# A change to a kernel

A Trainium2 kernel in Tile for eight cores. Each change is traced through the code before it is run; then its result is given, and at the end why.

## The inputs

From the reference program:

~~~python
D_MODEL = 1024
BATCH = 1
SEQ = 1024
DEPTH = 1
D_MIX = D_MODEL
D_POOL = D_MIX // 2
POOL_WINDOWS = (2, 4, 8, 16)
N_POOL_GROUPS = len(POOL_WINDOWS)
POOL_GROUP = D_POOL // N_POOL_GROUPS
HEAD_DIM = 64
D_ATTN = D_MIX - D_POOL
N_HEADS = D_ATTN // HEAD_DIM
N_KV_HEADS = 2
GQA_GROUP = N_HEADS // N_KV_HEADS
D_KV = N_KV_HEADS * HEAD_DIM
WINDOW = 128
BLOCK = 128
IN_WIDTHS = (D_POOL, D_POOL, D_ATTN, D_KV, D_KV, D_ATTN)
D_IN = sum(IN_WIDTHS)
EPS = 1e-6
NEG_INF = -1e30
kernel_name = "hybrid_pool_swa_sink_parallel_heads"
_drawn_inputs = setup_float32
def setup_float32(seed: int = 0) -> dict:
    key = jax.random.key(0)
    ks = jax.random.split(key, 9)
    x = jax.random.normal(ks[0], (BATCH, SEQ, D_MODEL), jnp.float32)
    w_in = jax.random.normal(ks[1], (DEPTH, D_MODEL, D_IN), jnp.float32) * D_MODEL ** -0.5
    pool_w = jax.random.normal(ks[2], (DEPTH, N_POOL_GROUPS, POOL_GROUP, POOL_GROUP), jnp.float32) * POOL_GROUP ** -0.5
    pool_scale = 1.0 + 0.1 * jax.random.normal(ks[3], (DEPTH, D_POOL), jnp.float32)
    attn_sinks = 0.5 * jax.random.normal(ks[4], (DEPTH, N_HEADS), jnp.float32)
    w_out = jax.random.normal(ks[5], (DEPTH, D_MIX, D_MODEL), jnp.float32) * D_MIX ** -0.5
    norm_pre = 1.0 + 0.1 * jax.random.normal(ks[6], (DEPTH, D_MODEL), jnp.float32)
    norm_post = 1.0 + 0.1 * jax.random.normal(ks[7], (DEPTH, D_MODEL), jnp.float32)
    return {"x": x, "w_in": w_in, "pool_w": pool_w, "pool_scale": pool_scale,
            "attn_sinks": attn_sinks, "w_out": w_out, "norm_pre": norm_pre, "norm_post": norm_post}
def setup_float32(seed=0):
    import zlib
    import numpy as np
    out = dict(_drawn_inputs(seed))
    spreads = {}
    factors = {'attn_sinks': 5.971}
    for name, (base, spread) in spreads.items():
        noise = np.random.default_rng([zlib.crc32(name.encode()), seed]).standard_normal(out[name].shape)
        drawn = base * np.exp(spread * noise) if base else spread * noise
        out[name] = __import__('jax').numpy.asarray(drawn.astype(out[name].dtype))
    for name, factor in factors.items():
        out[name] = (out[name] * factor).astype(out[name].dtype)
    return out
def setup_inputs():
    return {k: jnp.asarray(v).astype(jnp.bfloat16) for k, v in setup_float32(0).items()}
~~~

## The kernel

This version passes the check below. Lines that stand in the diff are not repeated here, as marked.

~~~python
import numpy as np
import ml_dtypes
import concourse.bass as bass
from concourse import mybir
from concourse.replica_groups import get_cc_xor_peer_info
BF = mybir.dt.bfloat16
F32 = mybir.dt.float32
# ... lines 8 to 55 stand in the diff
    wo = ins["w_out"][0].rearrange("(k p) c -> p k c", p=P)
    pw = ins["pool_w"][0].rearrange("g c d -> c g d")
    with (
        nc.allow_non_contiguous_dma(reason="small vectors"),
        tc.tile_pool(name="w", bufs=1) as wp,
        tc.tile_pool(name="ps", bufs=1, space=PSUM) as pp,
# ... lines 62 to 294 stand in the diff
                r = arm.logical % 8
# ... lines 296 to 302 stand in the diff
                        nc.sync.dma_start(out=out[0, q * P : (q + 1) * P, :], in_=gat[:, q, :])
                else:
                    peer = get_cc_xor_peer_info(arm.logical, r, node_id_4=arm.node_id_4)
                    cc.remote_dma(
                        gat[:, r, :], o_sb[:], remote_sem=cc.sems[r - 1],
                        pid=peer.peer_pid, routing_id=peer.peer_routing_id, dma_engine_mask=peer.peer_dma_mask,
                    )
~~~

## The check

Each version is built for the chip and then run in the instruction-level simulator with its race detector on. The run must end, and the outputs must be finite and agree with the reference within bounds. A version can fail by a data race, a semaphore race, a deadlock, NaN or inf, wrong values, a read of memory that it has not written, or a refusal by the build. The simulator fills memory that was never written with NaN and refuses most reads of bytes that still belong to an earlier tile. Tile gives a tile its slot at its first write; tiles of one tag take their slots in the order in which the code first writes them, while other ready work may be reordered; a deadlock over slots is found when the kernel is built.

## Change 1, to the kernel above

~~~diff
--- before.py
+++ after.py
@@ -8,48 +8,46 @@
 AF = mybir.ActivationFunctionType
 ALU = mybir.AluOpType
 PSUM = bass.MemoryType.PSUM
-POOL, SP = mybir.EngineType.Pool, mybir.EngineType.SP
+PE, ACT, DVE, POOL, SP = (
+    mybir.EngineType.PE,
+    mybir.EngineType.Activation,
+    mybir.EngineType.DVE,
+    mybir.EngineType.Pool,
+    mybir.EngineType.SP,
+)
 P = 128
 D = 1024
 KT = 8
 WINDOWS = (2, 4, 8, 16)
 EPS = 1e-6
 NEG = -1e30
-C_PC = 256
-NTAB = 256 + 4 * P
+NF = 4 + 8 + 1 + 64
 def input_shard_spec():
     return {}
 def _tables():
     i = np.arange(P)
-    tab = np.zeros((8, P, NTAB), np.float32)
-    pp = np.zeros((8, 32, 4 * P), np.float32)
-    f32 = np.zeros((P, 12), np.float32)
-    for r in range(8):
-        dist = i[:, None] + P - np.arange(2 * P)[None, :]
-        ok = (dist >= 0) & (dist < P)
-        if r == 0:
-            ok = ok & (np.arange(2 * P) >= P)[None, :]
-        tab[r, :, 0:256] = np.where(ok, -dist, NEG)
-        for j, w in enumerate(WINDOWS):
-            cnt = np.minimum(i + 1, w) if r == 0 else np.full(P, w)
-            band = ((i[:, None] <= i[None, :]) & (i[:, None] > i[None, :] - w)) / cnt[None, :]
-            tab[r, :, C_PC + j * P : C_PC + (j + 1) * P] = band - np.eye(P)
-            if r > 0:
-                prev = (i[:, None] - P > i[None, :] - w) / float(w)
-                pp[r, :, j * P : (j + 1) * P] = prev[96:128]
+    dist = i[:, None] + P - np.arange(2 * P)[None, :]
+    ok = (dist >= 0) & (dist < P)
+    ok0 = ok & (np.arange(2 * P) >= P)[None, :]
+    dm = np.stack([np.where(ok0 if r == 0 else ok, -dist, NEG) for r in range(8)])
+    f32 = np.zeros((8, P, NF), np.float32)
     for hd in range(8):
         slope = 2.0 ** -(hd + 1)
-        f32[:, 4 + hd] = slope
-        f32[64 * (hd % 2) : 64 * (hd % 2) + 64, hd // 2] = 0.125 / slope
-    return tab.astype(ml_dtypes.bfloat16), pp.astype(ml_dtypes.bfloat16), f32
+        f32[:, :, 4 + hd] = slope
+        f32[:, 64 * (hd % 2) : 64 * (hd % 2) + 64, hd // 2] = 0.125 / slope
+    f32[1:, :, 12] = 1.0
+    for j, w in enumerate(WINDOWS):
+        for r in range(8):
+            cnt = np.minimum(np.arange(16) + 1, w) if r == 0 else np.full(16, w)
+            f32[r, :, 13 + j * 16 : 13 + (j + 1) * 16] = (w / cnt)[None, :]
+    return dm.astype(ml_dtypes.bfloat16), f32
 def kernel(tc, ins, outs):
     nc = tc.nc
     x = ins["x"]
     out = outs[0]
-    tab_np, pp_np, f32_np = _tables()
+    dm_np, f32_np = _tables()
     t_id = nc.inline_tensor(np.eye(P, dtype=np.float32).astype(ml_dtypes.bfloat16), name="tab_id")
-    t_tab = nc.inline_tensor(tab_np, name="tab_tab")
-    t_pp = nc.inline_tensor(pp_np, name="tab_pp")
+    t_dm = nc.inline_tensor(dm_np, name="tab_dm")
     t_f32 = nc.inline_tensor(f32_np, name="tab_f32")
     xr = x[0]
     wi = ins["w_in"][0].rearrange("(k p) c -> p k c", p=P)
@@ -62,233 +60,344 @@
     ):
         def sb(shape, dt, name, **kw):
             return wp.tile(shape, dt, name=name, **kw)
+        def acc(shape, dt=F32):
+            return pp.tile(shape, dt, name="acc", bufs=4)
+        def tps(shape):
+            return pp.tile(shape, BF, name="tp", bufs=2)
+        def sc(shape):
+            return pp.tile(shape, F32, name="sc", bufs=2)
         ident = sb([P, P], BF, "ident")
-        vec = sb([12, P], BF, "vec")
-        gporow = sb([1, D], BF, "gporow")
+        rows = sb([1, 2 * D], BF, "rows")
+        psr = sb([4, P], BF, "psr")
         snk = sb([P, 8], BF, "snk")
-        f32 = sb([P, 12], F32, "f32")
-        nc.scalar.dma_start(out=ident[:], in_=t_id[:, :])
-        nc.scalar.dma_start(out=vec[0:8, :], in_=ins["norm_pre"][0].rearrange("(k p) -> k p", p=P))
-        nc.scalar.dma_start(out=vec[8:12, :], in_=ins["pool_scale"][0].rearrange("(k p) -> k p", p=P))
-        nc.gpsimd.dma_start(out=gporow[:], in_=ins["norm_post"][:, :])
-        nc.gpsimd.dma_start(out=snk[:], in_=ins["attn_sinks"][:, :].to_broadcast([P, 8]))
-        nc.gpsimd.dma_start(out=f32[:], in_=t_f32[:, :])
-        epsb = sb([P, 1], F32, "epsb")
-        scr = sb([P, 1], F32, "scr")
-        ones = sb([1, P], BF, "ones")
-        nc.vector.memset(epsb[:], EPS)
-        nc.vector.memset(ones[:], 1.0)
-        nc.scalar.activation(out=scr[:], in_=epsb[:], func=AF.Sqrt)
-        pid = nc.sync.partition_id()
         x2 = [sb([P, D], BF, f"x2_{b}") for b in range(2)]
-        nc.sync.dma_start(out=x2[1][:], in_=xr[bass.ds(pid * P, P), :])
-        nc.sync.dma_start(out=x2[0][:], in_=xr[bass.ds((pid + 7) % 8 * P, P), :])
+        ft = sb([P, NF], F32, "ft")
+        dm = sb([P, 256], BF, "dm")
         wkv = sb([P, KT, 256], BF, "wkv")
-        nc.sync.dma_start(out=wkv[:], in_=wi[:, :, 1536:1792])
         wq = [sb([P, KT, 256], BF, f"wq{i}") for i in range(2)]
-        for i in range(2):
-            nc.sync.dma_start(out=wq[i][:], in_=wi[:, :, 1024 + i * 256 : 1280 + i * 256])
-        tab = sb([P, NTAB], BF, "tab")
-        nc.sync.dma_start(out=tab[:], in_=t_tab[bass.ds(pid, 1), :, :].rearrange("o p c -> (o p) c"))
-        wu = [sb([P, 4, 512], BF, f"wu{i}") for i in range(2)]
-        for i in range(2):
-            nc.sync.dma_start(out=wu[i][:], in_=wi[:, 4 * i : 4 * i + 4, 0:512])
+        wu = [sb([P, KT, 256], BF, f"wu{i}") for i in range(2)]
+        wpg = [sb([P, KT, 256], BF, f"wpg{i}") for i in range(2)]
         wag = [sb([P, KT, 256], BF, f"wag{i}") for i in range(2)]
-        for i in range(2):
-            nc.sync.dma_start(out=wag[i][:], in_=wi[:, :, 1792 + i * 256 : 2048 + i * 256])
-        ppt = sb([P, 4 * P], BF, "ppt")
-        nc.sync.dma_start(out=ppt[96:128, :], in_=t_pp[bass.ds(pid, 1), :, :].rearrange("o p c -> (o p) c"))
         wgr = sb([P, 4, P], BF, "wgr")
-        nc.sync.dma_start(out=wgr[:], in_=pw)
-        wpg = [sb([P, KT, 256], BF, f"wpg{i}") for i in range(2)]
-        for i in range(2):
-            nc.sync.dma_start(out=wpg[i][:], in_=wi[:, :, 512 + i * 256 : 768 + i * 256])
         wos = [[sb([P, 4, 512], BF, f"wos{n}{kh}") for kh in range(2)] for n in range(2)]
-        for n in range(2):
-            for kh in range(2):
-                nc.sync.dma_start(out=wos[n][kh][:], in_=wo[:, kh * 4 : kh * 4 + 4, n * 512 : (n + 1) * 512])
-        vt = pp.tile([P, 12], BF, name="tp", bufs=2)
-        nc.tensor.transpose(out=vt[:], in_=vec[:], identity=ident[0:12, 0:12])
-        vcol = sb([P, 12], F32, "vcol")
-        nc.vector.tensor_copy(out=vcol[:], in_=vt[:])
-        gpo = sb([P, D], BF, "gpo")
-        for n in range(2):
-            gp_ = pp.tile([P, 512], F32, name="acc", bufs=4)
-            nc.tensor.matmul(gp_[:], lhsT=ones[:], rhs=gporow[:, n * 512 : (n + 1) * 512], start=True, stop=True)
-            nc.scalar.copy(out=gpo[:, n * 512 : (n + 1) * 512], in_=gp_[:])
-        nsk = sb([P, 8], F32, "nsk")
-        nc.vector.tensor_scalar(out=nsk[:], in0=snk[:], scalar1=-1.0, scalar2=None, op0=ALU.mult)
-        ss = sb([P, 2], F32, "ss")
-        sd = sb([P, 2], F32, "sd")
-        rstd = sb([P, 2], F32, "rstd")
-        junk = [sb([P, D], BF, f"junk{i}") for i in range(2)]
-        h2 = [sb([P, D], BF, f"h2_{b}") for b in range(2)]
-        nc.scalar.activation(out=junk[0][:], in_=x2[1][:], func=AF.Square, accum_out=ss[:, 1:2])
-        nc.vector.tensor_tensor_reduce(
-            out=junk[1][:], in0=x2[0][:], in1=x2[0][:], scale=1.0, scalar=0.0, op0=ALU.mult, op1=ALU.add,
-            accum_out=ss[:, 0:1],
-        )
-        nc.scalar.activation(out=sd[:], in_=ss[:], func=AF.Sqrt, scale=1.0 / D, bias=epsb[:])
-        nc.scalar.activation(out=scr[:], in_=sd[:, 0:1], func=AF.Tanh)
-        nc.vector.reciprocal(out=rstd[:], in_=sd[:])
-        hT = sb([P, KT, 256], BF, "hT")
-        for b in range(2):
-            nc.vector.tensor_scalar(out=h2[b][:], in0=x2[b][:], scalar1=rstd[:, b : b + 1], scalar2=None, op0=ALU.mult)
-        for k in range(KT):
-            tp = pp.tile([P, 256], BF, name="tp", bufs=2)
-            for b in range(2):
-                nc.tensor.transpose(out=tp[:, b * P : (b + 1) * P], in_=h2[b][:, k * P : (k + 1) * P], identity=ident[:])
-            if k % 2 == 0:
-                nc.vector.tensor_scalar(out=hT[:, k, :], in0=tp[:], scalar1=vcol[:, k : k + 1], scalar2=None, op0=ALU.mult)
-            else:
-                nc.scalar.activation(out=hT[:, k, :], in_=tp[:], func=AF.Copy, scale=vcol[:, k : k + 1])
-        kp = pp.tile([P, 256], F32, name="acc", bufs=4)
-        for k in range(KT):
-            nc.tensor.matmul(kp[:], lhsT=wkv[:, k, 0:P], rhs=hT[:, k, :], start=k == 0, stop=k == KT - 1)
-        kd = [sb([P, 256], BF, f"kd{i}") for i in range(2)]
-        nc.vector.tensor_copy(out=kd[0][0:64, :], in_=kp[0:64, :])
-        nc.scalar.copy(out=kd[0][64:128, :], in_=kp[0:64, :])
-        nc.vector.tensor_copy(out=kd[1][0:64, :], in_=kp[64:128, :])
-        nc.scalar.copy(out=kd[1][64:128, :], in_=kp[64:128, :])
-        vp = pp.tile([P, 2, P], F32, name="acc", bufs=4)
-        for b in range(2):
+        with tc.manual_schedule(engines={PE, ACT, DVE, POOL, SP}):
+            nc.scalar.dma_start(out=rows[:, 0:D], in_=ins["norm_pre"][:, :])
+            nc.scalar.dma_start(out=ident[:], in_=t_id[:, :])
+            nc.scalar.dma_start(out=rows[:, D : 2 * D], in_=ins["norm_post"][:, :])
+            nc.gpsimd.dma_start(out=psr[:], in_=ins["pool_scale"][0].rearrange("(k p) -> k p", p=P))
+            nc.gpsimd.dma_start(out=snk[:], in_=ins["attn_sinks"][:, :].to_broadcast([P, 8]))
+            pid = nc.sync.partition_id()
+            nc.sync.dma_start(out=x2[1][:], in_=xr[bass.ds(pid * P, P), :])
+            nc.sync.dma_start(out=x2[0][:], in_=xr[bass.ds((pid + 7) % 8 * P, P), :])
+            nc.sync.dma_start(out=ft[:], in_=t_f32[bass.ds(pid, 1), :, :].rearrange("o p c -> (o p) c"))
+            nc.sync.dma_start(out=wkv[:], in_=wi[:, :, 1536:1792])
+            nc.sync.dma_start(out=wq[0][:], in_=wi[:, :, 1024:1280])
+            nc.sync.dma_start(out=dm[:], in_=t_dm[bass.ds(pid, 1), :, :].rearrange("o p c -> (o p) c"))
+            nc.sync.dma_start(out=wq[1][:], in_=wi[:, :, 1280:1536])
+            for i in range(2):
+                nc.sync.dma_start(out=wu[i][:], in_=wi[:, :, i * 256 : i * 256 + 256])
+            for i in range(2):
+                nc.sync.dma_start(out=wpg[i][:], in_=wi[:, :, 512 + i * 256 : 768 + i * 256])
+            nc.sync.dma_start(out=wgr[:], in_=pw)
+            for i in range(2):
+                nc.sync.dma_start(out=wag[i][:], in_=wi[:, :, 1792 + i * 256 : 2048 + i * 256])
+            for n in range(2):
+                for kh in range(2):
+                    nc.sync.dma_start(out=wos[n][kh][:], in_=wo[:, kh * 4 : kh * 4 + 4, n * 512 : (n + 1) * 512])
+            epsb = sb([P, 1], F32, "epsb")
+            scr = sb([P, 1], F32, "scr")
+            ones = sb([1, P], BF, "ones")
+            wz = sb([P, 512], BF, "wz")
+            nc.vector.memset(wz[:], 0.0)
+            nc.vector.memset(epsb[:], EPS)
+            nc.vector.memset(ones[:], 1.0)
+            nc.scalar.activation(out=scr[:], in_=epsb[:], func=AF.Sqrt)
+            def warm(n):
+                for _ in range(n):
+                    wt = sc([P, 512])
+                    nc.tensor.matmul(wt[:], lhsT=wz[:, 0:P], rhs=wz[:], start=True, stop=True)
+            warm(5)
+            gpre = sb([P, D], BF, "gpre")
+            gpo = sb([P, D], BF, "gpo")
+            for n in range(2):
+                gp_ = acc([P, 512])
+                nc.tensor.matmul(gp_[:], lhsT=ones[:], rhs=rows[:, n * 512 : (n + 1) * 512], start=True, stop=True)
+                nc.vector.tensor_copy(out=gpre[:, n * 512 : (n + 1) * 512], in_=gp_[:])
+            gpp = []
+            for n in range(2):
+                gp_ = acc([P, 512])
+                nc.tensor.matmul(gp_[:], lhsT=ones[:], rhs=rows[:, D + n * 512 : D + (n + 1) * 512], start=True, stop=True)
+                gpp.append(gp_)
+            warm(6)
+            ss = sb([P, 2], F32, "ss")
+            sd = sb([P, 2], F32, "sd")
+            rstd = sb([P, 2], F32, "rstd")
+            rz = sb([P, 1], F32, "rz")
+            junk = [sb([P, D], BF, f"junk{i}") for i in range(2)]
+            xg = [sb([P, D], BF, f"xg{b}") for b in range(2)]
+            h2 = [sb([P, D], BF, f"h2_{b}") for b in range(2)]
+            hT = sb([P, KT, 256], BF, "hT")
+            for b in (1, 0):
+                nc.scalar.activation(out=junk[b][:], in_=x2[b][:], func=AF.Square, accum_out=ss[:, b : b + 1])
+                nc.scalar.activation(out=sd[:, b : b + 1], in_=ss[:, b : b + 1], func=AF.Sqrt, scale=1.0 / D, bias=epsb[:])
+                nc.vector.tensor_tensor(out=xg[b][:], in0=x2[b][:], in1=gpre[:], op=ALU.mult)
+            nc.scalar.activation(out=scr[:], in_=sd[:, 0:1], func=AF.Tanh)
+            for b in (1, 0):
+                nc.vector.reciprocal(out=rstd[:, b : b + 1], in_=sd[:, b : b + 1])
+                s_ = rstd[:, 1:2]
+                if b == 0:
+                    nc.vector.tensor_tensor(out=rz[:], in0=rstd[:, 0:1], in1=ft[:, 12:13], op=ALU.mult)
+                    s_ = rz[:]
+                tp = [tps([P, 4, P]) for _ in range(2)]
+                for n in range(2):
+                    sl = slice(n * 512, n * 512 + 512)
+                    nc.vector.tensor_scalar(out=h2[b][:, sl], in0=xg[b][:, sl], scalar1=s_, scalar2=None, op0=ALU.mult)
+                    for k in range(4):
+                        nc.tensor.transpose(
+                            out=tp[n][:, k, :], in_=h2[b][:, n * 512 + k * P : n * 512 + (k + 1) * P], identity=ident[:]
+                        )
+                nc.vector.tensor_copy(out=hT[:, 0:4, b * P : (b + 1) * P], in_=tp[0][:])
+                if b == 1:
+                    nc.vector.tensor_copy(out=hT[:, 4:8, b * P : (b + 1) * P], in_=tp[1][:])
+                else:
+                    nc.scalar.copy(out=hT[:, 4:8, b * P : (b + 1) * P], in_=tp[1][:])
+            nsk = sb([P, 8], F32, "nsk")
+            nc.vector.tensor_scalar(out=nsk[:], in0=snk[:], scalar1=-1.0, scalar2=None, op0=ALU.mult)
+            kde = [[sb([P, 256], BF, f"kd{g}{e}") for e in range(2)] for g in range(2)]
+            qT = [sb([P, P], BF, f"qT{t}") for t in range(4)]
+            s_sb = sb([P, 8, 256], F32, "s_sb")
+            prob = [sb([P, 256], BF, f"prob{i}") for i in range(8)]
+            mx = sb([P, 8], F32, "mx")
+            nm = sb([P, 8], F32, "nm")
+            se = sb([P, 8], F32, "se")
+            sx = sb([P, 8], F32, "sx")
+            rs = sb([P, 8], F32, "rs")
+            rinv = sb([P, 8], F32, "rinv")
+            kp = acc([P, 256])
             for k in range(KT):
-                nc.tensor.matmul(
-                    vp[:, b, :], lhsT=hT[:, k, b * P : (b + 1) * P], rhs=wkv[:, k, P:256], start=k == 0, stop=k == KT - 1
-                )
-        vh = sb([P, 2, P], BF, "vh")
-        nc.scalar.activation(out=vh[:], in_=vp[:], func=AF.Copy, scale=0.5)
-        qT = sb([P, 4, P], BF, "qT")
-        s_sb = sb([P, 8, 256], F32, "s_sb")
-        prob = sb([P, 8, 256], BF, "prob")
-        mx = sb([P, 8], F32, "mx")
-        nm = sb([P, 8], F32, "nm")
-        se = sb([P, 8], F32, "se")
-        sx = sb([P, 8], F32, "sx")
-        rs = sb([P, 8], F32, "rs")
-        rinv = sb([P, 8], F32, "rinv")
-        for g in range(2):
-            gs = slice(4 * g, 4 * g + 4)
-            for t in (2 * g, 2 * g + 1):
-                qp = pp.tile([P, P], F32, name="acc", bufs=4)
+                nc.tensor.matmul(kp[:], lhsT=wkv[:, k, 0:P], rhs=hT[:, k, :], start=k == 0, stop=k == KT - 1)
+            nc.vector.tensor_copy(out=kde[0][0][0:64, :], in_=kp[0:64, :])
+            nc.scalar.copy(out=kde[0][1][64:128, :], in_=kp[0:64, :])
+            def q_tile(t):
+                qp = acc([P, P])
                 for k in range(KT):
                     nc.tensor.matmul(
-                        qp[:], lhsT=wq[g][:, k, (t % 2) * P : (t % 2 + 1) * P], rhs=hT[:, k, P:256],
+                        qp[:], lhsT=wq[t // 2][:, k, (t % 2) * P : (t % 2 + 1) * P], rhs=hT[:, k, P:256],
                         start=k == 0, stop=k == KT - 1,
                     )
                 if t % 2 == 0:
-                    nc.vector.tensor_scalar(out=qT[:, t, :], in0=qp[:], scalar1=f32[:, t : t + 1], scalar2=None, op0=ALU.mult)
+                    nc.vector.tensor_scalar(out=qT[t][:], in0=qp[:], scalar1=ft[:, t : t + 1], scalar2=None, op0=ALU.mult)
                 else:
-                    nc.scalar.activation(out=qT[:, t, :], in_=qp[:], func=AF.Copy, scale=f32[:, t : t + 1])
-            for t in (2 * g, 2 * g + 1):
-                sp = pp.tile([P, 2, 256], F32, name="sc", bufs=2)
+                    nc.scalar.activation(out=qT[t][:], in_=qp[:], func=AF.Copy, scale=ft[:, t : t + 1])
+            def score(t):
+                sp = sc([P, 2, 256])
                 for e in range(2):
                     hd = 2 * t + e
                     eh = slice(64 * e, 64 * e + 64)
-                    nc.tensor.matmul(sp[:, e, :], lhsT=qT[eh, t, :], rhs=kd[g][eh, :], start=True, stop=True)
+                    nc.tensor.matmul(sp[:, e, :], lhsT=qT[t][eh, :], rhs=kde[t // 2][e][eh, :], start=True, stop=True)
+                for e in range(2):
+                    hd = 2 * t + e
                     nc.vector.tensor_tensor_reduce(
-                        out=s_sb[:, hd, :], in0=sp[:, e, :], in1=tab[:, 0:256], scale=f32[:, 4 + hd : 5 + hd],
+                        out=s_sb[:, hd, :], in0=sp[:, e, :], in1=dm[:], scale=ft[:, 4 + hd : 5 + hd],
                         scalar=-3.0e38, op0=ALU.add, op1=ALU.max, accum_out=mx[:, hd : hd + 1],
                     )
-            nc.vector.scalar_tensor_tensor(
-                out=nm[:, gs], in0=mx[:, gs], scalar=-1.0, in1=nsk[:, gs], op0=ALU.mult, op1=ALU.min
-            )
-            nc.vector.tensor_tensor(out=se[:, gs], in0=nm[:, gs], in1=nsk[:, gs], op=ALU.subtract)
-            for hd in range(4 * g, 4 * g + 4):
-                nc.scalar.activation(
-                    out=prob[:, hd, :], in_=s_sb[:, hd, :], func=AF.Exp, bias=nm[:, hd : hd + 1],
-                    accum_out=rs[:, hd : hd + 1],
-                )
-            nc.scalar.activation(out=sx[:, gs], in_=se[:, gs], func=AF.Exp)
-            nc.vector.tensor_tensor(out=rs[:, gs], in0=rs[:, gs], in1=sx[:, gs], op=ALU.add)
-            nc.vector.reciprocal(out=rinv[:, gs], in_=rs[:, gs])
-        ub = [sb([P, 512], BF, f"u{b}") for b in range(2)]
-        ups = [pp.tile([P, 512], F32, name="acc", bufs=4) for _ in range(2)]
-        for i in range(2):
+            def softmax_a(t):
+                ts_ = slice(2 * t, 2 * t + 2)
+                nc.vector.scalar_tensor_tensor(
+                    out=nm[:, ts_], in0=mx[:, ts_], scalar=-1.0, in1=nsk[:, ts_], op0=ALU.mult, op1=ALU.min
+                )
+                for hd in range(2 * t, 2 * t + 2):
+                    nc.scalar.activation(
+                        out=prob[hd][:], in_=s_sb[:, hd, :], func=AF.Exp, bias=nm[:, hd : hd + 1],
+                        accum_out=rs[:, hd : hd + 1],
+                    )
+            def softmax_b(g):
+                gs = slice(4 * g, 4 * g + 4)
+                nc.vector.tensor_tensor(out=se[:, gs], in0=nm[:, gs], in1=nsk[:, gs], op=ALU.subtract)
+                nc.scalar.activation(out=sx[:, gs], in_=se[:, gs], func=AF.Exp)
+            def softmax_c(g):
+                gs = slice(4 * g, 4 * g + 4)
+                nc.vector.tensor_tensor(out=rs[:, gs], in0=rs[:, gs], in1=sx[:, gs], op=ALU.add)
+                nc.vector.reciprocal(out=rinv[:, gs], in_=rs[:, gs])
+            q_tile(0)
+            q_tile(1)
+            nc.vector.tensor_copy(out=kde[1][0][0:64, :], in_=kp[64:128, :])
+            nc.scalar.copy(out=kde[1][1][64:128, :], in_=kp[64:128, :])
+            score(0)
+            score(1)
+            vp = acc([P, 2, P])
             for b in range(2):
-                for k in range(4 * i, 4 * i + 4):
-                    nc.tensor.matmul(
-                        ups[b][:], lhsT=hT[:, k, b * P : (b + 1) * P], rhs=wu[i][:, k % 4, :],
-                        start=k == 0, stop=k == KT - 1,
-                    )
-        nc.scalar.copy(out=ub[0][96:128, :], in_=ups[0][96:128, :])
-        nc.vector.tensor_copy(out=ub[1][:], in_=ups[1][:])
-        an = sb([P, 8, 64], BF, "an")
-        for g in range(2):
-            pt = pp.tile([P, 4, 2, P], BF, name="tp", bufs=2)
-            pT = sb([P, 4, 2, P], BF, "pT", bufs=2)
-            for j in range(4):
-                for c in range(2):
-                    nc.tensor.transpose(out=pt[:, j, c, :], in_=prob[:, 4 * g + j, c * P : (c + 1) * P], identity=ident[:])
-            nc.vector.tensor_copy(out=pT[:, 0:2], in_=pt[:, 0:2])
-            nc.scalar.copy(out=pT[:, 2:4], in_=pt[:, 2:4])
-            op = pp.tile([P, 4, 64], F32, name="sc", bufs=2)
-            for j in range(4):
-                for c in range(2):
-                    nc.tensor.matmul(
-                        op[:, j, :], lhsT=pT[:, j, c, :], rhs=vh[:, c, g * 64 : g * 64 + 64], start=c == 0, stop=c == 1
-                    )
-            nc.vector.tensor_tensor(
-                out=an[:, 4 * g : 4 * g + 4, :], in0=op[:],
-                in1=rinv[:, 4 * g : 4 * g + 4].unsqueeze(2).to_broadcast([P, 4, 64]), op=ALU.mult,
-            )
-        plp = pp.tile([P, 4, P], F32, name="acc", bufs=4)
-        for j in range(4):
-            js = slice(j * P, (j + 1) * P)
-            nc.tensor.matmul(plp[:, j, :], lhsT=ub[1][:, js], rhs=tab[:, C_PC + j * P : C_PC + (j + 1) * P], start=True, stop=False)
-            nc.tensor.matmul(plp[:, j, :], lhsT=ub[0][96:128, js], rhs=ppt[96:128, js], start=False, stop=True, tile_position=(96, 0))
-        pld = sb([P, 4, P], BF, "pld")
-        nc.scalar.activation(out=pld[:], in_=plp[:], func=AF.Copy, scale=0.5)
-        def gate(w, nm_):
-            sg = sb([P, 4, P], BF, "sg_" + nm_)
-            th = sb([P, 4, P], F32, "th_" + nm_)
-            gp = pp.tile([P, 4, P], F32, name="acc", bufs=4)
-            for t in range(4):
                 for k in range(KT):
                     nc.tensor.matmul(
-                        gp[:, t, :], lhsT=w[t // 2][:, k, (t % 2) * P : (t % 2 + 1) * P], rhs=hT[:, k, P:256],
+                        vp[:, b, :], lhsT=hT[:, k, b * P : (b + 1) * P], rhs=wkv[:, k, P:256],
                         start=k == 0, stop=k == KT - 1,
                     )
-            nc.scalar.activation(out=th[:], in_=gp[:], func=AF.Tanh, scale=0.5)
-            nc.vector.scalar_tensor_tensor(out=sg[:], in0=th[:], scalar=1.0, in1=gp[:], op0=ALU.add, op1=ALU.mult)
-            return sg
-        mixa = sb([P, 4, P], BF, "mixa")
-        mixp = sb([P, 4, P], BF, "mixp")
-        sg_a = gate(wag, "a")
-        at = pp.tile([P, 4, P], BF, name="tp", bufs=2)
-        for t in range(4):
-            nc.tensor.transpose(out=at[:, t, :], in_=an[:].rearrange("p h d -> p (h d)")[:, t * P : (t + 1) * P], identity=ident[:])
-        nc.vector.tensor_tensor(out=mixa[:], in0=at[:], in1=sg_a[:], op=ALU.mult)
-        mp = pp.tile([P, 4, P], F32, name="acc", bufs=4)
-        for j in range(4):
-            nc.tensor.matmul(mp[:, j, :], lhsT=wgr[:, j, :], rhs=pld[:, j, :], start=True, stop=True)
-        mps = sb([P, 4, P], F32, "mps")
-        for j in range(4):
-            nc.vector.tensor_scalar(out=mps[:, j, :], in0=mp[:, j, :], scalar1=vcol[:, 8 + j : 9 + j], scalar2=None, op0=ALU.mult)
-        sg_p = gate(wpg, "p")
-        nc.scalar.activation(out=scr[:], in_=epsb[:], func=AF.Sqrt)
-        nc.vector.tensor_tensor(out=mixp[:], in0=mps[:], in1=sg_p[:], op=ALU.mult)
-        yps = [pp.tile([P, 512], F32, name="acc", bufs=4) for _ in range(2)]
-        s2 = sb([P, 2], F32, "s2")
-        yg = [sb([P, 512], F32, f"yg{n}") for n in range(2)]
-        for n in range(2):
-            for k in range(KT):
-                lhsT = mixp[:, k, :] if k < 4 else mixa[:, k - 4, :]
-                nc.tensor.matmul(yps[n][:], lhsT=lhsT, rhs=wos[n][k // 4][:, k % 4, :], start=k == 0, stop=k == KT - 1)
-            nc.scalar.activation(out=junk[n][:, 0:512], in_=yps[n][:], func=AF.Square, accum_out=s2[:, n : n + 1])
-            nc.vector.tensor_tensor(out=yg[n][:], in0=yps[n][:], in1=gpo[:, n * 512 : (n + 1) * 512], op=ALU.mult)
-        m2 = sb([P, 1], F32, "m2")
-        d2 = sb([P, 1], F32, "d2")
-        r2 = sb([P, 1], F32, "r2")
-        nc.vector.tensor_tensor(out=m2[:], in0=s2[:, 0:1], in1=s2[:, 1:2], op=ALU.add)
-        nc.scalar.activation(out=d2[:], in_=m2[:], func=AF.Sqrt, scale=1.0 / D, bias=epsb[:])
-        nc.vector.reciprocal(out=r2[:], in_=d2[:])
-        o_sb = sb([P, D], BF, "o_sb")
-        for n in range(2):
-            sl = slice(n * 512, (n + 1) * 512)
-            nc.vector.scalar_tensor_tensor(
-                out=o_sb[:, sl], in0=yg[n][:], scalar=r2[:], in1=x2[1][:, sl], op0=ALU.mult, op1=ALU.add
+            vh = sb([P, 2, P], BF, "vh")
+            nc.scalar.activation(out=vh[:], in_=vp[:], func=AF.Copy, scale=0.5)
+            softmax_a(0)
+            q_tile(2)
+            q_tile(3)
+            softmax_a(1)
+            softmax_b(0)
+            score(2)
+            score(3)
+            us = sb([P, 4, 144], F32, "us")
+            for i in range(2):
+                up = acc([P, 2, 144])
+                for j in range(2):
+                    for k in range(KT):
+                        nc.tensor.matmul(
+                            up[:, j, :], lhsT=wu[i][:, k, j * P : (j + 1) * P], rhs=hT[:, k, 112:256],
+                            start=k == 0, stop=k == KT - 1,
+                        )
+                nc.scalar.copy(out=us[:, 2 * i : 2 * i + 2, :], in_=up[:])
+            softmax_a(2)
+            softmax_c(0)
+            softmax_a(3)
+            softmax_b(1)
+            l1 = sb([P, 4, 143], F32, "l1")
+            l2 = sb([P, 4, 141], F32, "l2")
+            l3 = sb([P, 137], F32, "l3")
+            sw = sb([P, 4, P], F32, "sw")
+            pld = sb([P, 4, P], BF, "pld")
+            def gadd(out_, a_, b_):
+                nc.gpsimd.tensor_tensor(out=out_, in0=a_, in1=b_, op=ALU.add)
+            gadd(sw[:, 0, :], us[:, 0, 16:144], us[:, 0, 15:143])
+            gadd(l1[:, 1:4, :], us[:, 1:4, 1:144], us[:, 1:4, 0:143])
+            gadd(sw[:, 1, :], l1[:, 1, 15:143], l1[:, 1, 13:141])
+            gadd(l2[:, 2:4, :], l1[:, 2:4, 2:143], l1[:, 2:4, 0:141])
+            gadd(sw[:, 2, :], l2[:, 2, 13:141], l2[:, 2, 9:137])
+            gadd(l3[:], l2[:, 3, 4:141], l2[:, 3, 0:137])
+            gadd(sw[:, 3, :], l3[:, 9:137], l3[:, 1:129])
+            nc.gpsimd.tensor_tensor(
+                out=sw[:, :, 0:16], in0=sw[:, :, 0:16], in1=ft[:, 13:77].rearrange("p (j i) -> p j i", j=4), op=ALU.mult
             )
+            for j, w in enumerate(WINDOWS):
+                nc.gpsimd.scalar_tensor_tensor(
+                    out=pld[:, j, :], in0=sw[:, j, :], scalar=1.0 / w, in1=us[:, j, 16:144], op0=ALU.mult, op1=ALU.subtract
+                )
+            an = sb([P, 8, 64], BF, "an")
+            def pv(g):
+                pT = []
+                for a in range(2):
+                    pt = tps([P, 2, 2, P])
+                    t_ = sb([P, 2, 2, P], BF, f"pT{a}", bufs=2)
+                    for j in range(2):
+                        for c in range(2):
+                            nc.tensor.transpose(
+                                out=pt[:, j, c, :], in_=prob[4 * g + 2 * a + j][:, c * P : (c + 1) * P], identity=ident[:]
+                            )
+                    if a == 0:
+                        nc.vector.tensor_copy(out=t_[:], in_=pt[:])
+                    else:
+                        nc.scalar.copy(out=t_[:], in_=pt[:])
+                    pT.append(t_)
+                return pT
+            def pv2(g, pT):
+                op = sc([P, 4, 64])
+                for j in range(4):
+                    for c in range(2):
+                        nc.tensor.matmul(
+                            op[:, j, :], lhsT=pT[j // 2][:, j % 2, c, :], rhs=vh[:, c, g * 64 : g * 64 + 64],
+                            start=c == 0, stop=c == 1,
+                        )
+                nc.vector.tensor_tensor(
+                    out=an[:, 4 * g : 4 * g + 4, :], in0=op[:],
+                    in1=rinv[:, 4 * g : 4 * g + 4].unsqueeze(2).to_broadcast([P, 4, 64]), op=ALU.mult,
+                )
+            def gate_mm(gp, w, ts_):
+                for t in ts_:
+                    for k in range(KT):
+                        nc.tensor.matmul(
+                            gp[:, t, :], lhsT=w[t // 2][:, k, (t % 2) * P : (t % 2 + 1) * P], rhs=hT[:, k, P:256],
+                            start=k == 0, stop=k == KT - 1,
+                        )
+            def gate_act(gp, nm_):
+                sg = sb([P, 4, P], BF, "sg_" + nm_)
+                th = sb([P, 4, P], F32, "th_" + nm_)
+                nc.scalar.activation(out=th[:], in_=gp[:], func=AF.Tanh, scale=0.5)
+                nc.vector.scalar_tensor_tensor(out=sg[:], in0=th[:], scalar=1.0, in1=gp[:], op0=ALU.add, op1=ALU.mult)
+                return sg, th
+            mixa = sb([P, 4, P], BF, "mixa")
+            mixp = sb([P, 4, P], BF, "mixp")
+            gpm = acc([P, 4, P])
+            gate_mm(gpm, wpg, (0, 1))
+            pT0 = pv(0)
+            gate_mm(gpm, wpg, (2, 3))
+            pv2(0, pT0)
+            sg_p, _ = gate_act(gpm, "p")
+            for n in range(2):
+                nc.scalar.copy(out=gpo[:, n * 512 : (n + 1) * 512], in_=gpp[n][:])
+            softmax_c(1)
+            pT1 = pv(1)
+            vt = tps([P, 4])
+            nc.tensor.transpose(out=vt[:], in_=psr[:], identity=ident[0:4, 0:4])
+            psc = sb([P, 4], F32, "psc")
+            nc.vector.tensor_scalar(out=psc[:], in0=vt[:], scalar1=0.5, scalar2=None, op0=ALU.mult)
+            gam = acc([P, 4, P])
+            gate_mm(gam, wag, (0, 1))
+            pv2(1, pT1)
+            mp = acc([P, 4, P])
+            for j in range(4):
+                nc.tensor.matmul(mp[:, j, :], lhsT=wgr[:, j, :], rhs=pld[:, j, :], start=True, stop=True)
+            for j in range(4):
+                nc.vector.scalar_tensor_tensor(
+                    out=mixp[:, j, :], in0=mp[:, j, :], scalar=psc[:, j : j + 1], in1=sg_p[:, j, :],
+                    op0=ALU.mult, op1=ALU.mult,
+                )
+            gate_mm(gam, wag, (2, 3))
+            at = tps([P, 4, P])
+            for t in range(4):
+                nc.tensor.transpose(
+                    out=at[:, t, :], in_=an[:].rearrange("p h d -> p (h d)")[:, t * P : (t + 1) * P], identity=ident[:]
+                )
+            sg_a, th_a = gate_act(gam, "a")
+            nc.scalar.activation(out=scr[:], in_=th_a[:, 0, 0:1], func=AF.Sqrt, scale=0.0, bias=epsb[:])
+            nc.vector.tensor_tensor(out=mixa[:], in0=at[:], in1=sg_a[:], op=ALU.mult)
+            segs = [(0, 512), (512, 256), (768, 256)]
+            yps = [acc([P, 512]), acc([P, 256]), acc([P, 256])]
+            s2 = sb([P, 3], F32, "s2")
+            yg = [sb([P, w], F32, f"yg{i}") for i, (o, w) in enumerate(segs)]
+            def ymm(i, kh):
+                o, w = segs[i]
+                n = o // 512
+                for k in range(4 * kh, 4 * kh + 4):
+                    lhsT = mixp[:, k, :] if k < 4 else mixa[:, k - 4, :]
+                    nc.tensor.matmul(
+                        yps[i][:], lhsT=lhsT, rhs=wos[n][kh][:, k % 4, o - 512 * n : o - 512 * n + w],
+                        start=k == 0, stop=k == KT - 1,
+                    )
+            def ysq(i):
+                o, w = segs[i]
+                nc.scalar.activation(out=junk[0][:, o : o + w], in_=yps[i][:], func=AF.Square, accum_out=s2[:, i : i + 1])
+            def ygm(i):
+                o, w = segs[i]
+                nc.vector.tensor_tensor(out=yg[i][:], in0=yps[i][:], in1=gpo[:, o : o + w], op=ALU.mult)
+            m2 = sb([P, 1], F32, "m2")
+            m3 = sb([P, 1], F32, "m3")
+            d2 = sb([P, 1], F32, "d2")
+            r2 = sb([P, 1], F32, "r2")
+            ymm(0, 0)
+            ymm(0, 1)
+            ysq(0)
+            ygm(0)
+            ymm(1, 0)
+            ymm(2, 0)
+            ymm(1, 1)
+            ysq(1)
+            ymm(2, 1)
+            ysq(2)
+            nc.vector.tensor_tensor(out=m2[:], in0=s2[:, 0:1], in1=s2[:, 1:2], op=ALU.add)
+            ygm(1)
+            nc.vector.tensor_tensor(out=m3[:], in0=m2[:], in1=s2[:, 2:3], op=ALU.add)
+            nc.scalar.activation(out=d2[:], in_=m3[:], func=AF.Sqrt, scale=1.0 / D, bias=epsb[:])
+            ygm(2)
+            nc.vector.reciprocal(out=r2[:], in_=d2[:])
+            o_sb = sb([P, D], BF, "o_sb")
+            for i, (o, w) in enumerate(segs):
+                nc.vector.scalar_tensor_tensor(
+                    out=o_sb[:, o : o + w], in0=yg[i][:], scalar=r2[:], in1=x2[1][:, o : o + w], op0=ALU.mult, op1=ALU.add
+                )
         gat = sb([P, 8, D], BF, "gat")
         with tc.collective(replica_groups=[list(range(8))], shared_outs=[gat[:]], sems=7, stream="g") as cc:
             for arm in tc.SwitchCoreId([POOL, SP], n=256):
@@ -296,7 +405,7 @@
                 if r == 0:
                     cc.wait_entry_barrier(synchronizes=[gat[:]])
                     nc.sync.dma_start(out=out[0, 0:P, :], in_=o_sb[:])
-                    for q in range(1, 8):
+                    for q in (1, 2, 4, 5, 6, 3, 7):
                         src = get_cc_xor_peer_info(arm.logical ^ q, q, node_id_4=arm.node_id_4)
                         cnt = bin(src.peer_dma_mask).count("1")
                         cc.wait_inc(cc.sems[q - 1], cnt, acquire=[gat[:, q, :]])
~~~

### Trace

1. The diff in order.
 - Header and `_tables`: the band tables go. `dm` [8,128,256] bf16 and an f32 table of 77 columns come in (slopes, a halo flag at column 12, 64 edge factors).
 - Pools: helpers `acc` (4 slots), `tps` (2) and `sc` (2), which together take 8 banks.
 - `tc.manual_schedule` over all engines, reordered loads, and `warm` matmuls into `sc`.
 - Norm: `gpre` broadcast, `xg`, per-block `h2`, and `rz` for the halo.
 - Attention: `kde[g][e]`, `q_tile`, `score` with its `e` loop split in two, and softmax in pieces.
 - Pool: GpSimd window sums over `us` replace the band matmuls.
 - Tail: gates reordered, `yps` in three segments, and collective waits in order 1,2,4,5,6,3,7.

2. Do the `acc` slots lock up in program order? `gpre` takes two tiles, and DVE copies free them. `gpp[0]` and `gpp[1]` hold two slots until the late `nc.scalar.copy(out=gpo...)`. That leaves two. `kp` takes one and q0 the other. q1 needs q0's slot, which DVE frees with `qT[0]`; that instruction stands on DVE before the `kde[1][0]` copy and needs nothing later. Slots come from a free pool, so q1 need not have `gpp`'s slot. `vp`, q2, q3 and the two `up` tiles then rotate through two slots, each freed by an earlier evacuation. `gpm` is freed by `gate_act`; after the `gpo` copies there are four slots for `gam`, `mp` and three `yps`. The third `yps` tile follows the release of `mp` or `gam`, whose readers do not depend on `ymm`. No cycle appears.

3. `tp`: block 1 uses two tiles, and both `hT` copies stand on DVE before block 0's `h2`, so block 0's transposes get slots. `pv(0)` and `pv(1)` use two each, and `vt` waits for the copy of `pt` a=0. `sc`: the warm tiles have only PE accesses; score 2 and score 3 reuse the banks that the reductions of score 0 and score 1 free. Closed.

4. Do the in-order engines cross each other? DVE runs qT0, kde[1][0], four reductions, nm0, qT2, nm1, se0, then four reductions. ACT runs kde[0][1], qT1, kde[1][1], vh, two exps, qT3, two exps, sx, and the `us` copies. PE runs q0, q1, scores 0 and 1, vp, q2, q3, scores 2 and 3, up. Each consumer's producer stands earlier on its own queue, with no backward dependence.

5. Pool arithmetic. Token t sits at `us` index 16+t. `l1[15+t]+l1[13+t]` covers 13+t to 16+t, which is w=4. `l2[13+t]+l2[9+t]` covers 9+t to 16+t, w=8. `l3[9+t]+l3[1+t]` covers 1+t to 16+t, w=16. Lengths are 143, 141 and 137, and every slice lies inside. On core 0 the flag is 0, so `rz` zeroes the halo block; the factor w/cnt times 1/w gives 1/cnt. The 0.5 formerly on `pld` is now on `psc`. All GpSimd operands are SBUF, and its elementwise work stays within each core's partitions.

6. Reads before writes: `kde[g][0]` is written on 0:64 and `kde[g][1]` on 64:128, and `kde[t // 2][e][eh, :]` reads just those halves. `l1[:, 0]` and `l2[:, 0:2]` are never read. `rows` is filled by two DMAs before its uses. `ft` and `dm` are loaded. Column 12 and columns 13:77 agree with `NF` = 77.

7. Accumulation groups: `gam` columns 0 and 1 finish before 2 and 3 start, and a start flag clears bits, not data, so finished sums stay. `ymm` interleaves segments 1 and 2, but each is its own tile, padded to a bank.

8. `score`, t=0. `sp = sc([P, 2, 256])` is 2 × 256 × 4 = 2048 bytes, exactly one bank. The first new loop issues e=0: `lhsT=qT[t][eh, :]` on partitions 0:64, into columns 0:256. Then e=1 issues at once, on partitions 64:128, into columns 256:512. K is 64 in both, so they lie in different, disjoint row tiles of the array: rows 0–63 and rows 64–127. Their outputs cover all four quadrants of the same bank.

9. What orders the two writes? Before the change, `tensor_tensor_reduce` on `sp[:, 0, :]` stood between the matmuls. It read the same bank from DVE, so the same-bank tracking across engines made the e=1 matmul wait for that read, which itself waited for the e=0 matmul. The split moves both reductions into a second `for e in range(2):` after both matmuls, and that chain is gone. Between two PE instructions only queue order remains.

10. Is queue order enough? The Trainium skill's tensor-engine page says matmuls in different row groups run concurrently, with starts about 4 ns apart, though they complete in order. Its PSUM page says different row tiles may not access one bank at the same time, that software must synchronise them, and that such writes raise `PSUM_COLLISION`, measured at four or more fp32 columns per matmul. Here each has 256 columns. Disjoint columns do not help, because the collision is per bank and quadrant. Separate `kde` tiles separate the SBUF operands, not the bank. It recurs for t=1, 2 and 3.

11. Does any other place pair row tiles? `mp`, `op`, `gam` and `yps` use K=128; the K=1 broadcasts go to separate tiles; `vt` with K=4 is alone in its bank. Only `score` does.

12. Tail: the waits keep index q with `cc.sems[q - 1]` and `gat[:, q, :]`; only their order changes, so each semaphore still has its own waiter and count. The sender is untouched.

13. Weighing: slots, schedule, pool sums and waits close. The open place is the pair of row-tile matmuls in `score`, adjacent on PE in every trip and writing one bank with only queue order between them. The forecast is a PSUM bank conflict at the first `score(0)`. What remains uncertain is whether the simulator overlaps such a pair.

Verdict before the run: it fails with a data race (chance of passing: 30 in 100).

### Result

The version was refused by the build.

~~~text
ValueError: I-425: Engine Pool is invalid for TensorScalarPtr instruction. Must be DVE. A scalar_tensor_tensor runs only on the Vector engine (DVE), and the compiler refuses the program. Use nc.vector.scalar_tensor_tensor
~~~

## Trying a fix

The message names the instruction TensorScalarPtr on engine Pool and says that `scalar_tensor_tensor` runs only on DVE. The one line that issues it on Pool is `nc.gpsimd.scalar_tensor_tensor(`, in the loop that writes `pld[:, j, :]` as `sw` times 1/w minus `us`. The change added that line with the window sums, and the loop emits it four times; the refusal is over the engine, before any value or order matters. Every other Pool compute line is `nc.gpsimd.tensor_tensor`, in `gadd` and in the edge-factor product, which the message does not name. A repair has to supply the same arithmetic in instructions that their engine accepts. Moving this one instruction to `nc.vector` does so, and the shifted sums stay on Pool, as the change intended.

~~~diff
--- before.py
+++ after.py
@@ -274,5 +274,5 @@
             )
             for j, w in enumerate(WINDOWS):
-                nc.gpsimd.scalar_tensor_tensor(
+                nc.vector.scalar_tensor_tensor(
                     out=pld[:, j, :], in0=sw[:, j, :], scalar=1.0 / w, in1=us[:, j, 16:144], op0=ALU.mult, op1=ALU.subtract
                 )
~~~

No Pool `scalar_tensor_tensor` remains. DVE now waits for the Pool sums before the `pv(0)` copy; those sums need only `ft` and the ACT copies of `us`, behind earlier PE work, so no cycle arises, and no tile or slot is added. Both inputs start at partition 0. The refusal may have hidden the pair of row-tile matmuls into one bank in `score`, which this patch leaves alone; that is the main risk to the run. Chance of passing: 62 in 100.

The patched version failed with a data race.

~~~text
concourse.bass_interp.WorkerRaceCondition: Worker process crashed during simulation: 1 (exit code 1), 2 (exit code 1), 3 (exit code 1), 4 (exit code 1), 5 (exit code 1), 6 (exit code 1), 7 (exit code 1), 8 (exit code 1)
Worker 1 raised bass_rust.PsumBankConflict: PSUM bank conflict (core 0): PE WRITE(sc_298) and the earlier PE WRITE(sc_298) both use PSUM bank 1, partitions 0-31, and nothing orders them: the earlier instruction is PE instruction #112 and engine PE is only synchronized with PE instructions through #94. PSUM collision: two Tensor Engine matmuls from different row tiles (stationary operands at SBUF partitions 0 and 64, tiling mode 64x128) write the same PSUM bank quadrant (partitions 0-127 and 0-127) without ordering. The PE array runs different row tiles of one tiling mode concurrently; on trn2  [cut]
[cut]
~~~

### A second try, on top of the first

The first try's cause was right: the build now accepts the program, and a second fault that the refusal hid shows. It is the one of steps 8 to 10. The message, which is cut, names tile `sc_298` in PSUM bank 1, stationary operands at SBUF partitions 0 and 64, and tiling mode 64x128: these are the e=0 and e=1 matmuls of `score`. The earlier write is PE instruction #112, while PE is synchronized only through #94, so nothing orders the later write behind it. The line that set it off is the second `for e in range(2):`, which moved the reduction out from between them. A repair can supply either that order or separate banks. A tile per head gives each row tile its own bank and keeps both matmuls ahead of the reductions.

~~~diff
--- before.py
+++ after.py
@@ -191,13 +191,13 @@
                     nc.scalar.activation(out=qT[t][:], in_=qp[:], func=AF.Copy, scale=ft[:, t : t + 1])
             def score(t):
-                sp = sc([P, 2, 256])
+                sp = [sc([P, 256]) for _ in range(2)]
                 for e in range(2):
                     hd = 2 * t + e
                     eh = slice(64 * e, 64 * e + 64)
-                    nc.tensor.matmul(sp[:, e, :], lhsT=qT[t][eh, :], rhs=kde[t // 2][e][eh, :], start=True, stop=True)
+                    nc.tensor.matmul(sp[e][:], lhsT=qT[t][eh, :], rhs=kde[t // 2][e][eh, :], start=True, stop=True)
                 for e in range(2):
                     hd = 2 * t + e
                     nc.vector.tensor_tensor_reduce(
-                        out=s_sb[:, hd, :], in0=sp[:, e, :], in1=dm[:], scale=ft[:, 4 + hd : 5 + hd],
+                        out=s_sb[:, hd, :], in0=sp[e][:], in1=dm[:], scale=ft[:, 4 + hd : 5 + hd],
                         scalar=-3.0e38, op0=ALU.add, op1=ALU.max, accum_out=mx[:, hd : hd + 1],
                     )
~~~

Each head now writes its own bank, since two live tiles never share one, and PSUM stays at 4 + 2 + 2 = 8 banks. A `score` takes both `sc` slots, so the next one waits for its reductions on DVE; these need no later PE work, so no slot cycle appears. That wait also orders any reuse of a bank by the other row tile. What remains is a fault in the pool, tail or collective part that the early stop may have hidden. Chance of passing: 84 in 100.

The patched version passed the check.

The run confirms that both faults are gone in the check; the patched version was not run on a chip. The second patch cures the bank conflict, because the paired matmuls write separate banks. It gives up room in `sc`: one `score` now fills both slots, so the next waits on the previous one's reductions. The first patch puts the final `pld` step on DVE, which there waits for the Pool sums. The printed lines show no further place to mend.

## Why change 1 failed

Two rules decide the case. By the build's message, a `scalar_tensor_tensor` runs on DVE and is refused on Pool. Before the change, the printed lines issued each one on `nc.vector`.

By the Trainium skill's PSUM page, different row tiles may not access one bank at the same time, and software must keep them apart. Tile gives two TensorE accesses to one bank of one tile, with no other engine's access between them, queue order alone, which does not do so. Before the change, the DVE reduction between the two matmuls of `score` kept them apart.

On a chip. The build refuses this version, so no program exists and nothing reaches a chip.

The trace in hindsight. Step 5 stopped short. Its sums and slices are right, and it stated "All GpSimd operands are SBUF, and its elementwise work stays within each core's partitions", which is true but checks memory and partitions, not whether Pool takes the instruction. Step 13 then went wrong: it counted the pool sums among the parts that close and took the matmul pair in `score` for the open place, so the verdict forecast a data race where the build refused the program.

Steps 8 to 10 hold. They named a real second fault, which the refusal hid and which the run after the first try reported. The doubt in step 13, whether the simulator overlaps such a pair, is settled by that run: it reports the pair as unordered. The patched version, with a bank for each head, passed.

To carry over. When a change moves arithmetic to `nc.gpsimd`, check each new instruction for whether Pool accepts it, not only whether its operands are in SBUF; `scalar_tensor_tensor` is accepted on DVE only. A refusal by the build can hide a race, so a fault that the trace has found still needs its own repair: matmuls from different row tiles of one tiling mode that write the same PSUM bank quadrant conflict unless a wait or an explicit drain orders them; separate banks are one way to keep them apart.
